# A change to a kernel

A Trainium2 kernel in Tile. Each change is traced through the code before it is run; then its result is given, and at the end why.

## The inputs

From the reference program:

~~~python
D_MODEL = 1024
BATCH = 1
SEQ = 512
DEPTH = 1
CHUNK = 64
PLE_DIM = 256
BRANCH_WIDTH = D_MODEL // 2
N_BRANCH = 4
SG_BLOCK = 128
SG_GROUPS = 4
SG_WIDTH = BRANCH_WIDTH
GLA_HEADS = 4
GLA_DK = 64
GLA_DV = BRANCH_WIDTH // GLA_HEADS
GLA_RANK = 16
GLA_TAU = 16.0
ATT_HEADS = 8
ATT_HD = BRANCH_WIDTH // ATT_HEADS
ATT_BAND = 9
MAX_REL = 256
REL_TABLE = CHUNK + MAX_REL
CONV_WIDTH = BRANCH_WIDTH
CONV_K = 31
D_FF = 4 * D_MODEL
EPS = 1e-6
NEG_INF = -1e30
IN_SPLITS = (SG_WIDTH, SG_WIDTH,
             GLA_HEADS * GLA_DK, GLA_HEADS * GLA_DK, GLA_HEADS * GLA_DV, GLA_HEADS * GLA_DV, GLA_RANK,
             ATT_HEADS * ATT_HD, ATT_HEADS * ATT_HD, ATT_HEADS * ATT_HD,
             CONV_WIDTH, CONV_WIDTH)
IN_COLS = 2 * SG_WIDTH + 2 * GLA_HEADS * GLA_DK + 2 * GLA_HEADS * GLA_DV + GLA_RANK + 3 * ATT_HEADS * ATT_HD + 2 * CONV_WIDTH
kernel_name = "hybrid_gated_branch_streaming_encoder"
_drawn_inputs = setup_inputs
def setup_inputs(seed: int = 0) -> dict:
    key = jax.random.key(seed)
    ks = iter(jax.random.split(key, 40))
    def nrm(shape, scale):
        return scale * jax.random.normal(next(ks), shape, jnp.float32)
    def gain(shape):
        return 1.0 + nrm(shape, 0.05)
    L = DEPTH
    return {
        "x": nrm((BATCH, SEQ, D_MODEL), 1.0),
        "p": nrm((DEPTH, BATCH, SEQ, PLE_DIM), 1.0),
        "norm1_g": gain((L, D_MODEL)),
        "w_in": nrm((L, D_MODEL, IN_COLS), D_MODEL ** -0.5),
        "sg_ln_g": gain((L, SG_WIDTH)),
        "sg_ln_b": nrm((L, SG_WIDTH), 0.02),
        "sg_w": nrm((L, SG_GROUPS, SG_BLOCK, SG_BLOCK), SG_BLOCK ** -0.5),
        "sg_b": 1.0 + nrm((L, SG_GROUPS, SG_BLOCK), 0.1),
        "gla_w_a2": nrm((L, GLA_RANK, GLA_HEADS * GLA_DK), GLA_RANK ** -0.5),
        "gla_b_a": nrm((L, GLA_HEADS * GLA_DK), 0.1),
        "gla_norm_g": gain((L, GLA_HEADS * GLA_DV)),
        "att_rel_bias": nrm((L, ATT_HEADS, REL_TABLE), 0.5),
        "conv_dw_w": nrm((L, CONV_K, CONV_WIDTH), CONV_K ** -0.5),
        "conv_dw_b": nrm((L, CONV_WIDTH), 0.02),
        "conv_ln_g": gain((L, CONV_WIDTH)),
        "conv_ln_b": nrm((L, CONV_WIDTH), 0.02),
        "w_branch": nrm((L, N_BRANCH, BRANCH_WIDTH, D_MODEL), BRANCH_WIDTH ** -0.5),
        "w_gate": nrm((L, N_BRANCH, D_MODEL, D_MODEL), D_MODEL ** -0.5),
        "b_gate": nrm((L, N_BRANCH, D_MODEL), 0.02),
        "w_out": nrm((L, D_MODEL, D_MODEL), D_MODEL ** -0.5),
        "norm2_g": gain((L, D_MODEL)),
        "w_ff1": nrm((L, D_MODEL, D_FF), D_MODEL ** -0.5),
        "w_ff2": nrm((L, D_FF, D_MODEL), D_FF ** -0.5),
        "norm3_g": gain((L, D_MODEL)),
        "w_ple_gate": nrm((L, D_MODEL, D_MODEL), D_MODEL ** -0.5),
        "b_ple_gate": nrm((L, D_MODEL), 0.02),
        "w_ple": nrm((L, PLE_DIM, D_MODEL), PLE_DIM ** -0.5),
        "final_g": gain((D_MODEL,)),
    }
def setup_inputs(seed=0):
    import zlib
    import numpy as np
    out = dict(_drawn_inputs(seed))
    spreads = {}
    factors = {'sg_ln_g': 4.318,
     'sg_ln_b': 21.851,
     'gla_b_a': 4.424,
     'gla_norm_g': 3.877,
     'conv_dw_b': 4.948,
     'conv_ln_g': 3.456,
     'conv_ln_b': 8.0,
     'b_gate': 8.0,
     'norm3_g': 36.272,
     'b_ple_gate': 200.0,
     'sg_b': 3.862,
     'att_rel_bias': 4.308}
    for name, (base, spread) in spreads.items():
        noise = np.random.default_rng([zlib.crc32(name.encode()), seed]).standard_normal(out[name].shape)
        drawn = base * np.exp(spread * noise) if base else spread * noise
        out[name] = __import__('jax').numpy.asarray(drawn.astype(out[name].dtype))
    for name, factor in factors.items():
        out[name] = (out[name] * factor).astype(out[name].dtype)
    return out
~~~

## The kernel

This version passes the check below. Parts that the changes do not touch are left out, as marked.

~~~python
from contextlib import ExitStack
import concourse.bass as bass
import concourse.tile as tile
from concourse import mybir
F32 = mybir.dt.float32
F32R = mybir.dt.float32r
I32 = mybir.dt.int32
AF = mybir.ActivationFunctionType
OP = mybir.AluOpType
PSUM = bass.MemoryType.PSUM
S = 512
D = 1024
BW = 512
EPS = 1e-6
NKD = D // 128
NKB = BW // 128
DFF = 4096
CONV_K = 31
SPLITS = (512, 512, 256, 256, 512, 512, 16, 512, 512, 512, 512, 512)
NAMES = ("sg_u", "sg_v", "g_q", "g_k", "g_v", "g_r", "g_a", "a_q", "a_k", "a_v", "c_a", "c_g")
COL = {}
_o = 0
for _n, _w in zip(NAMES, SPLITS):
    COL[_n] = _o
    _o += _w
VEC = {}
_o = 0
for _n, _w in (("n1", 8), ("n2", 8), ("n3", 8), ("dwb", 4), ("slg", 4), ("glag", 4), ("clg", 4), ("clb", 4),
               ("bg", 32), ("dww", 4 * CONV_K)):
    VEC[_n] = _o
    _o += _w
NVEC = _o
HALF0 = VEC["glag"]
W_SLOTS = 5
LEAD = 3
RAW = 4
FILL = 0.85
WARM = 4
E_SLOTS = 26
PAD = 16
SUMS = {"Q1": ("11",), "Q2": ("21",), "Q5": ("11", "12"), "Q6": ("11", "12", "22"), "Q7": ("12", "22"),
        "Q3": ("22",), "Q4": ("11", "12", "22", "21")}
ONTO = {"Q5": "Q1", "Q6": "Q5", "Q4": "Q6"}
ORDER = "Q1 F0 Q2 F1 Q5 F2 F3 Q6 F4 F5 Q7 F6 Q3 F7 Q4".split()
ORDER_LAST = "Q1 Q5 Q2 U0 Q6 Q3 Q7 U1 Q4".split()
MAKE = {"Q1": "s1", "Q2": "s2", "Q5": "s3", "F3": "s4", "Q6": "n22", "F5": "next a11", "Q4": "next a12"}
MAKE_LAST = {"Q1": "a12", "Q5": "s2", "Q2": "s4", "U0": "s3", "Q6": "n22"}
USES = {"Q1": "a11", "Q2": "a12", "Q5": "s1", "Q6": "s2", "Q7": "s3", "Q3": "s4", "Q4": "n22"}
GATES = ((1, 0), (1, 1), (0, 0), (0, 1), (3, 0), (3, 1))
GATE_SUMS = {"Q5": ("11", "12"), "Q1": ("11",), "Q6": ("11", "12", "22"), "Q2": ("21",), "Q7": ("12", "22"),
             "Q3": ("22",), "Q4": ("11", "12", "22", "21")}
GATE_ONTO = {"Q6": "Q5", "Q4": "Q6"}
GATE_ORDER = "Q5 Q1 B0 B1 Q6 Q2 Q3 Q7 B2 B3 Q4".split()
def gate_steps():
    out = []
    for i, e in enumerate(GATES + (None,)):
        for p in GATE_ORDER:
            if p in ("B0", "B1"):
                out.append((p, GATES[i - 1]) if i else ("S", 2 + int(p[1])))
            elif e is not None:
                out.append((p, e))
    return out
def layout():
    out = []
    loads = []
    at = {}
    def flush():
        for i in range(len(at.setdefault("done", [])), len(out)):
            at["done"].append(i)
            loads.append(((i,), out[i][-1], None))
    tok = lambda n: [("tok", "w_in", COL[n], 512, (2 * i, 2 * i + 1), 1024) for i in range(4)]
    ch = lambda n, m: ("ch", "w_in", COL[n] + 128 * m, 1024)
    out += tok("a_v")
    out += [("gka", i, 816 if i < 2 else 544) for i in range(3)]
    out += tok("g_v")
    for m in range(4):
        out += [ch("a_q", m), ch("a_k", m)]
    for m in range(4):
        out += [ch("c_g", m), ch("c_a", m)]
    out += [ch("g_q", m) for m in range(2)]
    out += [ch("g_r", m) for m in range(4)]
    def branch(n):
        for m in range(8):
            out.append(("gate", n, m, 1024))
            if m % 2 == 0:
                out.append(("br", n, m // 2, 1024))
    branch(2)
    out += tok("sg_v")
    out += [ch("sg_u", m) for m in range(2)]
    flush()
    last = {}
    blocks = {}
    for p, e in gate_steps():
        if p == "S":
            out.append(ch("sg_u", e))
            flush()
        elif p[0] == "B":
            if int(p[1]) % 2 == 0:
                out.append(("br", e[0], 2 * e[1] + int(p[1]) // 2, 1024))
                flush()
        else:
            if p == "Q5":
                for b in ("11", "12", "21", "22"):
                    blocks[b] = len(out)
                    out.append(("gblock", *e, int(b[0]) - 1, int(b[1]) - 1, 1024))
                    at["done"].append(blocks[b])
            old = GATE_ONTO.get(p)
            new = GATE_SUMS[p][len(GATE_SUMS[old]) if old else 0:]
            loads.append((tuple(blocks[b] for b in new), 1024, last[old] if old else None))
            last[p] = len(loads) - 1
    out += [("ch", "w_out", 128 * m, 1024) for m in range(8)]
    flush()
    ff1 = lambda g, m: ("ch", "w_ff1", 1024 * g + 128 * m, 1024)
    out += [ff1(0, m) for m in range(8)]
    flush()
    for g in range(4):
        blocks = {}
        for e in ("11", "12", "21", "22"):
            for h in range(2):
                blocks[e, h] = len(out)
                out.append(("ff2", g, int(e[0]) - 1, int(e[1]) - 1, h, 1024))
                at["done"].append(blocks[e, h])
        last = {}
        for e in ORDER if g < 3 else ORDER_LAST:
            if e[0] == "F":
                out.append(ff1(g + 1, int(e[1])))
                flush()
            elif e[0] == "U":
                out.append(("tok", "w_ple", 512 * int(e[1]), 512, (0, 1), 1024))
                flush()
            else:
                for h in range(2):
                    old = ONTO.get(e) if g < 3 or e != "Q5" else None
                    new = SUMS[e][len(SUMS[old]) if old else 0:]
                    loads.append((tuple(blocks[n, h] for n in new), 1024, last[old, h] if old else None))
                    last[e, h] = len(loads) - 1
    for half in range(2):
        out += [("tok", "w_ple_gate", 512 * half, 512, (2 * i, 2 * i + 1), 1024) for i in (2, 3, 0, 1)]
    flush()
    return out, loads
PIECES, LOADS = layout()
BY_DMA = {j for j, (srcs, n, onto) in enumerate(LOADS) if PIECES[srcs[0]][0] in ("gate", "br") and PIECES[srcs[0]][1] == 2
          or PIECES[srcs[0]][1:3] == ("w_in", COL["sg_v"])}
GROWN = {e[2] for e in LOADS if e[2] is not None}
def build(tc, x, w, vec, wa2, sgw, rows, rb, pt, out):
    nc = tc.nc
    PE, ACT, DVE, POOL = nc.tensor, nc.scalar, nc.vector, nc.gpsimd
    ctx = ExitStack()
    gpool = ctx.enter_context(tc.tile_pool(name="sb", bufs=1, reuse_waits="tile"))
    ppool = ctx.enter_context(tc.tile_pool(name="ps", bufs=1, space=PSUM))
    ctx.enter_context(tc.manual_schedule())
    early = ExitStack()
    epool = early.enter_context(tc.tile_pool(name="early", bufs=1, reuse_waits="tile"))
    attention = ExitStack()
    apool = attention.enter_context(tc.tile_pool(name="attention", bufs=1, reuse_waits="tile"))
    cnt = [0]
    cost = {"pe": 0.0, "dve": 0.0}
    def name(p):
        cnt[0] += 1
        return f"{p}{cnt[0]}"
    def U(dt=F32):
        return epool.tile([128, 512], dt, tag="u", bufs=E_SLOTS, name=name("u"))
    def X(dt=F32R):
        return gpool.tile([128, 512], dt, tag="x", bufs=16, name=name("x"))
    def H(dt=F32):
        return gpool.tile([128, 512], dt, tag="h", bufs=8, name=name("h"))
    def V():
        return gpool.tile([128, 512], F32, tag="v", bufs=3, name=name("v"))
    def bank():
        return ppool.tile([128, 512], F32, tag="bank", bufs=8, name=name("b"))
    def small(n):
        return gpool.tile([128, n], F32, tag=f"s{n}", bufs=8, name=name("s"))
    def size(ap):
        n = 1
        for d in ap.shape[1:]:
            n *= d
        return n
    def tt(o, a, b, op):
        cost["dve"] += 125 + 1.095 * size(o)
        return DVE.tensor_tensor(o, a, b, op=op)
    def stt(o, a, s, b, op0, op1):
        cost["dve"] += (125 if isinstance(s, float) else 190) + 1.095 * size(o)
        return DVE.scalar_tensor_tensor(o, a, s, b, op0=op0, op1=op1)
    def ts(o, a, s1, s2, op0, op1=None):
        cost["dve"] += 125 + 0.83 * size(o)
        if op1 is None:
            return DVE.tensor_scalar(o, a, s1, None, op0=op0)
        return DVE.tensor_scalar(o, a, s1, s2, op0=op0, op1=op1)
    def copy(o, a, **k):
        return ACT.activation(o, a, AF.Copy, **k)
    def mm(o, l, r, start, stop, **k):
        n = max(size(r), 256)
        cost["pe"] += n / 2.4 * (1 if r.dtype == F32R else 4) + 13
        PE.matmul(o, l, r, start=start, stop=stop, **k)
    def transpose(o, i):
        cost["pe"] += 110
        PE.transpose(o, i, ident)
    def split(src, slot=None):
        hi, lo = (slot or U)(F32R), (slot or U)(F32R)
        copy(hi, src)
        tt(lo, src, hi.bitcast(F32), OP.subtract)
        return hi, lo
    def splits(srcs):
        his, los = [X() for _ in srcs], [X() for _ in srcs]
        for hi, src in zip(his, srcs):
            copy(hi, src)
        for hi, lo, src in zip(his, los, srcs):
            tt(lo, src, hi.bitcast(F32), OP.subtract)
        return list(zip(his, los))
    def col(n, i):
        return vecs[:, VEC[n] + i:VEC[n] + i + 1]
    ident = gpool.tile([128, 128], F32, name="ident")
    later = gpool.tile([128, 128], F32, name="later")
    jp = gpool.tile([128, 128], I32, name="jp")
    mean = gpool.tile([128, 128], F32, name="mean")
    ind = gpool.tile([128, 2], F32, name="ind")
    ones = gpool.tile([128, 1], F32, name="ones")
    mhalf = gpool.tile([128, 16], F32, name="mhalf")
    vecs = gpool.tile([128, NVEC], F32, name="vecs")
    sq3 = gpool.tile([128, 2, 4], F32, name="sq3")
    gpool.tile([128, PAD], F32, name="pad")
    warm = U()
    raws, parts, grown = {}, {}, {}
    late = {}
    state = {"dma": 0, "split": 0}
    def load_piece():
        j = state["dma"]
        if j >= len(LOADS):
            return
        srcs, n, onto = LOADS[j]
        if onto is None:
            if j in GROWN:
                t = late["pool"].tile([128, 1024], F32, tag="grow", bufs=late["grow"], name=name("grow"))
            else:
                t = gpool.tile([128, 1024], F32, tag="raw", bufs=RAW, name=name("raw"))
            for a, b in ((0, 512), (512, n)) if j == 0 else ((0, n),):
                nc.sync.dma_start(t[:, a:b], w[srcs[0], :, a:b])
            srcs = srcs[1:]
        else:
# ... lines 240 to 246 left out
    def split_piece(between=None):
# ... lines 248 to 250 left out
        hi = gpool.tile([128, 1024], F32R, tag="wh", bufs=W_SLOTS, name=name("wh"))
        lo = gpool.tile([128, 1024], F32R, tag="wl", bufs=W_SLOTS, name=name("wl"))
# ... lines 253 to 261 left out
                tt(lo[:, a:b], t[:, a:b], hi[:, a:b].bitcast(F32), OP.subtract)
        parts[j] = (hi, lo)
        state["split"] += 1
        while state["dma"] < min(state["split"] + RAW, len(LOADS)) and (LOADS[state["dma"]][2] or 0) < state["split"]:
            load_piece()
    def prefetch(last, lead, most=2):
        k = 0
        while state["split"] < len(LOADS) and state["split"] <= last + lead:
            if state["split"] > last and k >= most:
                break
            split_piece()
            k += 1
    side = []
    filler = []
    def advance(point="start"):
        for e in list(side):
            if e[2] != point:
                continue
            if e[1] > 0:
                e[1] -= 1
                continue
            try:
                r = next(e[0])
                e[1:] = (0, r) if isinstance(r, str) else (r or 0, "start")
            except StopIteration:
                side.remove(e)
    def start(g, wait=0, first=False):
        side.insert(0 if first else len(side), [g, wait, "start"])
    def fill():
        while filler and cost["dve"] < FILL * cost["pe"]:
            try:
                next(filler[0])
            except StopIteration:
                filler.pop(0)
    now = [None]
    def middle():
        advance("mid")
        prefetch(*now[0])
    def step(last, mms, evac, own=True, lead=LEAD):
        prefetch(last, 0)
        now[0] = (last, lead)
        advance()
        b = bank() if own else None
        mms(b)
        fill()
        if evac is not None:
            evac(b)
        return b
    def tok_steps(key, pieces, xs, nw, after, counts=None, lead=LEAD):
        bs = [bank() for _ in range(4)]
        k0 = 0
        for i in range(pieces):
            n = counts[i] if counts else 2
            def mms(_, i=i, n=n, k0=k0):
                for k in range(n):
                    if k == n // 2:
                        middle()
                    for tb in range(4):
                        tok_mm(bs[tb][:, :nw], base[key] + i, k, tb, xs[k0 + k], nw, k0 + k == 0, k0 + k == NKD - 1)
            step(base[key] + i, mms, None, own=False, lead=lead)
            k0 += n
        for tb in range(4):
            after(tb, bs[tb])
    def ch_mm(b, j, xs, c0=0, width=128):
        hi, lo = parts[j]
        n = len(xs)
        sl = lambda t, k: t[:, k * width + c0:k * width + c0 + 128]
        seq = []
        for k in range(n - 1):
            seq += [(hi, k, 0), (hi, k, 1)]
        seq += [(lo, k, 0) for k in range(n - 1)]
        seq += [(hi, n - 1, 0), (hi, n - 1, 1), (lo, n - 1, 0)]
        for i, (t, k, q) in enumerate(seq):
            if i == len(seq) // 2:
                middle()
            mm(b, sl(t, k), xs[k][q], i == 0, i == len(seq) - 1)
    def tok_mm(o, j, i, tb, xk, nw, first, last, c0=0, cn=None):
        hi, lo = parts[j]
        c = slice(i * nw + c0, i * nw + c0 + (cn or nw))
        t = slice(tb * 128, tb * 128 + 128)
        mm(o, xk[0][:, t], hi[:, c], first, False)
        mm(o, xk[0][:, t], lo[:, c], False, False)
        mm(o, xk[1][:, t], hi[:, c], False, last)
    def power(ms, n):
        r = small(n)
        POOL.tensor_tensor(r, ms, mhalf[:, :n], op=OP.pow)
        return r
    def token_stats(b, ss, n=4, c0=0):
        for tb in range(4):
            mm(b[:, c0 + tb:c0 + tb + 1], ss[:, tb * 128:tb * 128 + 128], ones, True, True)
    def spread(r, c0=0):
        b = bank()
        for tb in range(4):
            transpose(b[:, tb * 128:tb * 128 + 128], r[:, c0 + tb:c0 + tb + 1].to_broadcast([128, 128]))
        return b
    def row(i):
        t = U()
        nc.sync.dma_start(t, bass.AP(tensor=rows.tensor, offset=rows.offset + i * 512, ap=[[0, 128], [1, 512]]))
        return t
    POOL.iota(jp, pattern=[[1, 128]], base=0, channel_multiplier=-1)
    DVE.memset(warm, 0.0)
    ACT.activation(ones, warm[:, 0:1], AF.Exp)
    DVE.memset(ones, 1.0)
    xs_raw = []
    def load_x():
        t = H()
        nc.sync.dma_start(t, x[len(xs_raw)])
        xs_raw.append(t)
    load_x()
    nc.sync.dma_start(vecs, vec)
    load_piece()
    load_x()
    load_x()
    load_piece()
    load_x()
    load_x()
    load_piece()
    load_x()
    load_x()
    load_x()
    load_piece()
    b = bank()
    for i in range(WARM):
        PE.matmul(b[:, 0:256], warm[:, 0:128], warm[:, 0:256], start=True, stop=True)
    DVE.tensor_scalar(ident, jp, 0.0, None, op0=OP.is_equal)
    DVE.memset(mhalf, -0.5)
    base = {}
    j = 0
    for key, n in (("a_v", 4), ("gka", 3), ("g_v", 4), ("qk", 8), ("conv", 8), ("g_q", 2), ("g_r", 4), ("br2", 12),
                   ("sg_v", 4), ("sg_u", 2)):
        base[key] = j
        j += n
    for p, e in gate_steps():
        if p not in ("B1", "B3"):
            base[p, e] = j
            j += 1
    for key, n in (("w_out", 8), ("ff", 8)):
        base[key] = j
        j += n
    for g in range(4):
        for e in ORDER if g < 3 else ORDER_LAST:
            base[e, g] = j
            j += 2 if e[0] == "Q" else 1
    for key in ("ple0", "ple1"):
        base[key] = j
        j += 4
    assert j == len(LOADS)
    ss = None
    xg = []
    vb = [bank() for _ in range(4)]
    xn = []
    st = {}
    for k in range(NKD):
        def scaled(k=k):
            hi, lo = U(F32R), U(F32R)
            copy(hi, xs_raw[k], scale=col("n1", k))
            stt(lo, xs_raw[k], col("n1", k), hi.bitcast(F32), OP.mult, OP.subtract)
            xg.append((hi, lo))
        if k == 0:
            scaled()
        if k % 2 == 0 or k > 4:
            split_piece(scaled if k > 4 else None)
        if k and k <= 4 or k > 4 and len(xg) == k:
            scaled()
        sq = U()
        ACT.activation(sq, xs_raw[k], AF.Square)
        if ss is None:
            ss = sq
        else:
            n_ = U()
            POOL.tensor_tensor(n_, ss, sq, op=OP.add)
            ss = n_
        if k == NKD - 1:
            b = bank()
            token_stats(b, ss)
            ms = small(4)
            ts(ms, b[:, 0:4], 1.0 / D, EPS, OP.mult, OP.add)
            r1 = power(ms, 4)
        for tb in range(4):
            tok_mm(vb[tb], k // 2, k % 2, tb, xg[k], 512, k == 0, k == NKD - 1)
        if k == NKD - 2:
            DVE.memset(ind, 0.0)
            DVE.memset(ind[0:64, 0:1], 1.0 / 16)
            DVE.memset(ind[64:128, 1:2], 1.0 / 16)
            DVE.memset(mean, 1.0 / BW)
            DVE.tensor_scalar(later, jp, 0.0, 1.0 / 16, op0=OP.is_lt, op1=OP.mult)
            DVE.memset(later[64:128, 0:64], 0.0)
            ts(vecs[:, HALF0:], vecs[:, HALF0:], 0.5, None, OP.mult)
    av = []
    for tb in range(4):
        av.append([])
        for i in range(2):
            t = U(F32R)
            v = t.rearrange("p (h q d) -> p h q d", h=4, q=2)
            src = vb[tb][:, i * 256:i * 256 + 256].rearrange("p (h d) -> p h d", h=4)
            copy(v[:, :, 0], src, scale=r1[:, tb:tb + 1])
            stt(v[:, :, 1], src, r1[:, tb:tb + 1], v[:, :, 0].bitcast(F32), OP.mult, OP.subtract)
            av[tb].append(t)
    def normalise():
        b = spread(r1)
        r1b = U()
        copy(r1b, b)
        yield
        for k in range(0, NKD, 2):
            ts_ = [U(), U()]
            for i in range(2):
                stt(ts_[i], xs_raw[k + i], col("n1", k + i), r1b, OP.mult, OP.mult)
            xn.extend(splits(ts_))
            yield
    wa2t = U()[0:33, 0:256]
    nc.sync.dma_start(wa2t, wa2)
    pads = []
    gk, gv, gq, gs, yb = [], [], [], [], [None] * 4
    alr = epool.tile([128, 64], F32, name="alr")
    def gla():
        b = bank()
        for tb in range(4):
            transpose(b[0:16, tb * 128:tb * 128 + 128], alr[:, tb * 16:tb * 16 + 16])
        at = U()
        POOL.memset(at[0:32], 0.0)
        copy(at[0:16], b[0:16])
        POOL.memset(at[32:33], 1.0)
        yield
        la = []
        for i in range(2):
            z = bank()
            for q in range(2):
                tb = 2 * i + q
                mm(z[:, q * 256:q * 256 + 256], at[0:33, tb * 128:tb * 128 + 128], wa2t, True, True)
            la.append(z)
        es = []
        for i in range(2):
            e = U()
            ACT.activation(e, la[i], AF.Abs)
            es.append(e)
        for e in es:
            ACT.activation(e, e, AF.Exp, scale=-1.0)
        for i in range(2):
            ACT.activation(es[i], es[i], AF.Ln, bias=1.0)
            stt(es[i], la[i], 0.0, es[i], OP.min, OP.subtract)
        la = es
        yield 1
        kd = []
        tot = bank()
        for i in range(2):
            b = bank()
            mm(b, later, la[i], True, True)
            e = U()
            ACT.activation(e, b, AF.Exp)
            tt(e, e, gk[i], OP.mult)
            kd.append(e)
        for tb in range(4):
            for pr in range(2):
                c = pr * 8 + tb * 2
                mm(tot[:, c:c + 2], la[tb // 2][:, (tb % 2) * 256 + pr * 128:(tb % 2) * 256 + pr * 128 + 128],
                   ind, True, True)
        dec = small(16)
        ACT.activation(dec, tot[:, 0:16], AF.Exp)
        yield 1
        while not pads:
            yield
        sts = []
        for c in range(8):
            tb, r0 = c // 2, 64 * (c % 2)
            b = bank()
            s = U()
            qq = [slice(pr * 256, pr * 256 + 256) for pr in range(2)]
            for pr, q in enumerate(qq):
                mm(b[:, q], kd[tb // 2][r0:r0 + 64, (tb % 2) * 256 + pr * 128:(tb % 2) * 256 + pr * 128 + 128],
                   gv[tb][r0:r0 + 64, q], True, True)
            for pr, q in enumerate(qq):
                if c:
                    stt(s[:, q], sts[-1][:, q], dec[:, pr * 8 + c:pr * 8 + c + 1], b[:, q], OP.mult, OP.add)
                else:
                    copy(s[:, q], b[:, q])
            sts.append(s)
            if c % 2:
                yield
        while len(gs) < 4:
            yield
        on = []
        for tb in range(4):
            o = [bank(), bank()]
            for c in (2 * tb, 2 * tb + 1):
                for h in range(4):
                    pr, r0 = h // 2, 64 * (h % 2)
                    mm(o[h % 2][64 * (c % 2):64 * (c % 2) + 64, pr * 128:pr * 128 + 128],
                       gq[pr][r0:r0 + 64, c * 64:c * 64 + 64],
                       sts[c][r0:r0 + 64, pr * 256 + (h % 2) * 128:pr * 256 + (h % 2) * 128 + 128], True, True)
            q, t = U(), U()
            ms = small(4)
            for i in range(2):
                ACT.activation(q[:, i * 256:i * 256 + 256], o[i][:, :256], AF.Square)
            cost["dve"] += 600
            DVE.tensor_reduce(ms, q.rearrange("p (h e) -> p h e", h=4), axis=mybir.AxisListType.X, op=OP.add)
            ts(ms, ms, 1.0 / 128, EPS, OP.mult, OP.add)
            r = power(ms, 4)
            for i in range(2):
                tt(t[:, i * 256:i * 256 + 256].rearrange("p (h e) -> p h e", h=2),
                   o[i][:, :256].rearrange("p (h e) -> p h e", h=2),
                   r[:, 2 * i:2 * i + 2, None].to_broadcast([128, 2, 128]), OP.mult)
            on.append(t)
            yield
        yield 1
        for h in range(4):
            b = bank()
            for tb in range(4):
                transpose(b[:, tb * 128:tb * 128 + 128], on[tb][:, ((h % 2) * 2 + h // 2) * 128:][:, :128])
            y = U()
            stt(y, b, col("glag", h), gs[h], OP.mult, OP.mult)
            yb[h] = split(y, H)
            if h % 2:
                yield
    start(normalise(), 0)
    def after(tb, b):
        if tb % 2 == 0:
            gk.append(H())
        copy(gk[-1][:, (tb % 2) * 256:(tb % 2) * 256 + 256], b[:, 0:256], scale=r1[:, tb:tb + 1])
        copy(alr[:, tb * 16:tb * 16 + 16], b[:, 256:272], scale=r1[:, tb:tb + 1])
    tok_steps("gka", 3, xg, 272, after, (3, 3, 2))
    start(gla(), 1, True)
    def after(tb, b):
        t = H()
        copy(t, b, scale=r1[:, tb:tb + 1])
        gv.append(t)
    tok_steps("g_v", 4, xg, 512, after)
    xg = xs_raw = None
    qs, ks_, ysum, yc = {}, {}, {}, [None] * 4
    order = (3, 2, 0, 1)
    at_q = {3: (0, 0), 2: (1, 0), 0: (1, 384), 1: (2, 0)}
    at_k = {0: (0, 0), 1: (1, 0), 3: (1, 384), 2: (2, 0)}
    def rel_load(h):
        m = V()
        nc.sync.dma_start(m, bass.AP(tensor=rb.tensor, offset=rb.offset + h * 639, ap=[[1, 128], [1, 512]]))
        rels[h] = m
    rels = {}
    for h in range(2):
        rel_load(h)
    def stacked(b, scale):
        t = apool.tile([128, 2, 512], F32R, tag="stack", bufs=6, name=name("stack"))
        for i in range(2):
            copy(t[0:64, i], b[64 * i:64 * i + 64], scale=scale)
        for i in range(2):
            stt(t[64:128, i], b[64 * i:64 * i + 64], scale, t[0:64, i].bitcast(F32), OP.mult, OP.subtract)
        return t
    def swapped(s):
        t = apool.tile([128, 2, 512], F32R, tag="stack", bufs=6, name=name("stack"))
        POOL.dma_start(t[0:64], s[64:128])
        POOL.dma_start(t[64:128], s[0:64])
        return t
    def head(h):
        hp, r0 = divmod(h, 2)
        r0 *= 64
        if h < 6:
            rel_load(h + 2)
        yield "mid"
        rel = rels.pop(h)
        POOL.memset(rel[0:64, 0:64], -1e30)
        q1, q2, k1 = (t[:, h % 2] for t in (*qs[hp], ks_[hp]))
        p = [U() for _ in range(3)]
        mx, nmx, sm, rc = small(4), small(4), small(4), small(4)
        sc = [bank() for _ in range(3)]
        def rows_of(t, b_):
            i, c = at_q[b_]
            return t[i][:, c:c + 128 * (b_ + 1)]
        for b_ in order:
            o = rows_of(sc, b_)
            n = 128 * (b_ + 1)
            tq = slice(b_ * 128, b_ * 128 + 128)
            mm(o, q1[:, tq], k1[:, 0:n], True, False)
            mm(o, q2[:, tq], k1[:, 0:n], False, True)
        for b_ in order:
            n = 128 * (b_ + 1)
            cost["dve"] += 80 + 1.05 * n
            DVE.tensor_tensor_reduce(out=rows_of(p, b_), in0=rows_of(sc, b_), in1=rel[:, 0:n][:, ::-1],
                                     scale=1.0, scalar=-3e38, op0=OP.add, op1=OP.max,
                                     accum_out=mx[:, b_:b_ + 1])
        ts(nmx, mx, -1.0, None, OP.mult)
        yield
        for b_ in order:
            pb = rows_of(p, b_)
            ACT.activation(pb, pb, AF.Exp, bias=nmx[:, b_:b_ + 1], accum_out=sm[:, b_:b_ + 1])
        yield "mid"
        DVE.reciprocal(rc, sm)
        for b_ in order:
            pb = rows_of(p, b_)
            ts(pb, pb, rc[:, b_:b_ + 1], None, OP.mult)
        yield
        tp = [bank() for _ in range(3)]
        for jb in (0, 1, 3, 2):
            i, c = at_k[jb]
            for b_ in range(jb, 4):
                transpose(tp[i][:, c + (b_ - jb) * 128:c + (b_ - jb) * 128 + 128],
                          rows_of(p, b_)[:, jb * 128:jb * 128 + 128])
        th, tl = [], []
        for i, n in ((0, 512), (1, 512), (2, 256)):
            hi, lo = U(F32R), U(F32R)
            copy(hi[:, :n], tp[i][:, :n])
            tt(lo[:, :n], tp[i][:, :n], hi[:, :n].bitcast(F32), OP.subtract)
            th.append(hi)
            tl.append(lo)
        yield
        o = bank()
        for jb in range(4):
            i, c = at_k[jb]
            n = 512 - 128 * jb
            v = av[jb][h // 4][:, (h % 4) * 128:(h % 4) * 128 + 128]
            dst = o[:, 128 * jb:512]
            mm(dst, v, th[i][:, c:c + n], jb == 0, False)
            mm(dst, v, tl[i][:, c:c + n], False, jb == 3)
# ... lines 672 to 681 left out
        def evac_q(b, hp=hp):
            t = stacked(b, 0.125)
            qs[hp] = (t, swapped(t))
        def evac_k(b, hp=hp):
            ks_[hp] = stacked(b, 1.0)
            start(head(2 * hp), 0)
            start(head(2 * hp + 1), 1)
# ... lines 689 to 691 left out
    def pair_split(pair, out):
        his, los = [U(F32R) for _ in pair], [U(F32R) for _ in pair]
        for hi, t in zip(his, pair):
            copy(hi, t)
        yield
        for hi, lo, t in zip(his, los, pair):
            tt(lo, t, hi.bitcast(F32), OP.subtract)
        out.extend(zip(his, los))
    acc = [None] * 4
    yd = []
    def taps():
        for t in range(CONV_K):
            for m in range(4):
                src = pads[m][:, t:t + 512]
                wc = vecs[:, VEC["dww"] + m * CONV_K + t:VEC["dww"] + m * CONV_K + t + 1]
                if t == 0:
                    acc[m] = U()
                    ts(acc[m], src, wc, col("dwb", m), OP.mult, OP.add)
                else:
                    stt(acc[m], src, wc, acc[m], OP.mult, OP.add)
                yield
        start(conv_norm(), 0)
# ... lines 714 to 758 left out
    for m in range(4):
        hold = {}
        def evac_g(b, hold=hold):
            t = U()
            ACT.activation(t, b, AF.Tanh, scale=0.5)
            hold["t"] = t
        def evac_a(b, hold=hold, m=m):
            t = epool.tile([128, 544], F32, name=f"pad{m}")
            DVE.memset(t[:, 0:CONV_K - 1], 0.0)
            stt(t[:, CONV_K - 1:CONV_K - 1 + 512], hold["t"], 1.0, b, OP.add, OP.mult)
            pads.append(t)
            if m == 3:
                filler.append(taps())
                cost["pe"] = cost["dve"] = 0.0
# ... lines 773 to 776 left out
        def evac(b):
            t = H()
            copy(t, b, scale=0.125)
            gq.append(t)
# ... lines 781 to 783 left out
        def evac(b):
            t = U()
            ACT.activation(t, b, AF.Tanh, scale=0.5)
            stt(t, t, 1.0, b, OP.add, OP.mult)
            gs.append(t)
# ... lines 789 to 791 left out
    def wait_for(ready):
        while side and not ready():
            advance()
            advance("mid")
    def merge(m, th, b, last=False):
        if merged[m] is None:
            merged[m] = U()
            stt(merged[m], th, 1.0, b, OP.add, OP.mult)
        else:
            stt(th, th, 1.0, b, OP.add, OP.mult)
            tt(merged[m], merged[m], th, OP.add)
        if last:
            hi, lo = U(F32R), U(F32R)
            copy(hi, merged[m], scale=0.5)
            stt(lo, merged[m], 0.5, hi.bitcast(F32), OP.mult, OP.subtract)
            merged[m] = (hi, lo)
    def gate_tanh(o, i, n, m):
        ACT.activation(o, i, AF.Tanh, scale=0.5, bias=col("bg", n * 8 + m))
    def branch(n, key, ys):
        j = base[key]
        for m in range(8):
            gj = j + (m // 2) * 3 + (0 if m % 2 == 0 else 2)
            bj = j + (m // 2) * 3 + 1
            gb = step(max(gj, bj), lambda b, gj=gj: ch_mm(b, gj, xn), None)
            def evac(b, m=m, gb=gb):
                th = U()
                gate_tanh(th, gb, n, m)
                merge(m, th, b)
            step(max(gj, bj), lambda b, bj=bj, m=m: ch_mm(b, bj, ys, c0=(m % 2) * 128, width=256), evac)
    wait_for(lambda: yc[3] is not None)
    attention.close()
    mpool = late["pool"] = early.enter_context(tc.tile_pool(name="gates", bufs=1, reuse_waits="tile"))
# ... lines 824 to 826 left out
    def quarter(i, k, q, f):
        return xn[4 * k + f][q][:, 256 * i:256 * i + 256]
    def combine():
        def parts_of(n, src):
            t = mpool.tile([128, 2, 4, 256], F32R, name=n)
            for h in range(2):
                copy(t[:, 0, 2 * h:2 * h + 2], src[h])
            yield "mid"
            for h in range(2):
                tt(t[:, 1, 2 * h:2 * h + 2], src[h], t[:, 0, 2 * h:2 * h + 2].bitcast(F32), OP.subtract)
            yield
            xsum[n] = [[t[:, q, f] for q in range(2)] for f in range(4)]
        va = [t.rearrange("p (k t) -> p k t", k=2) for t in x4]
        vt = mpool.tile([128, 2, 512], F32, tag="gb", bufs=1, name=name("vb"))
        vb = [vt[:, h].rearrange("p (k t) -> p k t", k=2) for h in range(2)]
        def add(v, f, i, k, op):
            o = v[f // 2][:, f % 2]
            for q in range(2):
                tt(o, o, quarter(i, k, q, f).bitcast(F32), op)
        def difference(v, f, a, b):
            o = v[f // 2][:, f % 2]
            tt(o, quarter(*a, 0, f).bitcast(F32), quarter(*b, 0, f).bitcast(F32), OP.subtract)
            tt(o, o, quarter(*a, 1, f).bitcast(F32), OP.add)
            tt(o, o, quarter(*b, 1, f).bitcast(F32), OP.subtract)
# ... lines 851 to 865 left out
    def last_sum():
        for f in range(4):
            copy(quarter(1, 0, 0, f), x4[f // 2][:, 256 * (f % 2):256 * (f % 2) + 256])
        yield "mid"
        for f in range(4):
            tt(quarter(1, 0, 1, f), x4[f // 2][:, 256 * (f % 2):256 * (f % 2) + 256],
               quarter(1, 0, 0, f).bitcast(F32), OP.subtract)
        xsum["s4"] = [[quarter(1, 0, q, f) for q in range(2)] for f in range(4)]
# ... lines 874 to 880 left out
    def sg_norm(tb, t):
        bs, ag, sh = small(6), small(2), small(1)
        DVE.bn_stats(bs, t)
        DVE.bn_aggr(ag, bs)
        ts(sh, ag[:, 1:2], EPS, None, OP.add)
        r = power(sh, 1)
        yield
        ts(t, t, ag[:, 0:1], r, OP.subtract, OP.mult)
    def sg_bias():
        yield 1
        b = bank()
        for g in range(4):
            mm(b[:, g * 128:g * 128 + 128], rowt[0][:, g * 128:g * 128 + 128], sgt[:, g, :], True, True)
        tt(rowt[1], rowt[1], b, OP.add)
# ... lines 895 to 909 left out
    def after(tb, b):
        t = U()
        ACT.activation(t, b, AF.Gelu_apprx_tanh)
        vn.append(t)
        start(sg_norm(tb, t), tb)
    start(sg_bias(), 0)
    tok_steps("sg_v", 4, xn, 512, after)
    def sg_u(m, j):
        def evac(b):
            t = U()
            ACT.activation(t, b, AF.Gelu_apprx_tanh)
            su.append(t)
            if m == 3:
                start(sg_mix(), 0)
                start(last_sum(), 0, True)
        step(j, lambda b: ch_mm(b, j, xn), evac)
# ... lines 926 to 930 left out
    def load_residual():
        for m in range(8):
            t = H()
            nc.sync.dma_start(t, x[m])
            xr.append(t)
            yield
# ... lines 937 to 941 left out
    def gate_product(p, e):
# ... lines 943 to 959 left out
        def evac(_):
            b = gb[bk]
            b2 = b.rearrange("p (m t) -> p m t", m=2)
            if p == "Q1":
                ga[e] = mpool.tile([128, 2, 512], F32, tag="ga", bufs=2, name=name("ga"))
                copy(ga[e][:, :, 0:256], b2)
            elif p == "Q5":
                gc[e] = mpool.tile([128, 2, 512], F32, tag="gb", bufs=1, name=name("gb"))
# ... lines 968 to 987 left out
    def branch_product(m, e):
        n, u = e
        j = base[f"B{m // 2 * 2}", e]
        if m == 2 and u == 0:
            wait_for(done[n])
        th = (ga, gc)[m // 2][e][:, m % 2]
        step(j, lambda b: ch_mm(b, j, ys_of[n], c0=(m % 2) * 128, width=256),
             lambda b: merge(4 * u + m, th, b, last=n == 3))
# ... lines 996 to 1006 left out
    def add_square(t):
        q = U() if ssq["s"] is not None else V()
        ACT.activation(q, t, AF.Square)
        if ssq["s"] is None:
            ssq["s"] = q
        else:
            tt(ssq["s"], ssq["s"], q, OP.add)
    def scaled_split(t, g):
        hi, lo = X(), X()
        copy(hi, t, scale=g)
        stt(lo, t, g, hi.bitcast(F32), OP.mult, OP.subtract)
        return hi, lo
    for m in range(8):
        def evac(b, m=m):
            h = xr[m]
            tt(h, h, b, OP.add)
            hg.append(scaled_split(h, col("n2", m)))
            hs.append(h)
            add_square(h)
# ... lines 1026 to 1033 left out
    lpool = late["pool"] = ctx.enter_context(tc.tile_pool(name="late", bufs=1, reuse_waits="tile"))
    rn = {}
    def norm_stats():
        b = bank()
        token_stats(b, ssq["s"])
        ms = small(4)
        ts(ms, b[:, 0:4], 1.0 / D, EPS, OP.mult, OP.add)
        r = power(ms, 4)
        ssq["s"] = None
        yield
        b = spread(r)
        t = V()
        copy(t, b)
        rn["n2"] = t
    start(norm_stats(), 1)
    held = []
    act = {}
    def ff_evac(b, g, m):
        held.append((b, g, m))
        if "n2" in rn:
            while held:
                ff_one(*held.pop(0))
    def ff_one(b, g, m):
        if m % 4 == 0:
            act[g, m // 4] = lpool.tile([128, 4, 512], F32, tag="act", bufs=3, name=name("act"))
        a = act[g, m // 4][:, m % 4]
        stt(a, b, 0.0, rn["n2"], OP.max, OP.mult)
        ACT.activation(a, a, AF.Square)
    ht = {}
    def to_tokens():
        for half in range(2):
            for tb in range(4):
                b = bank()
                for k in range(4):
                    transpose(b[:, k * 128:k * 128 + 128], hs[half * 4 + k][:, tb * 128:tb * 128 + 128])
                t = ht[tb, half] = lpool.tile([128, 512], F32, tag="ht", bufs=8, name=name("ht"))
                copy(t, b)
                yield
        hs.clear()
    combos = {}
    def block(g, i, k):
        return act[g, k][:, :, 256 * i:256 * i + 256]
    def make(g, n):
# ... lines 1077 to 1083 left out
        else:
            if n in ("s1", "s3"):
                combos[n] = lpool.tile([128, 4, 256], F32, tag=n, bufs=1, name=name(n))
# ... lines 1087 to 1095 left out
        t = lpool.tile([128, 2, 4, 256], F32R, tag="combo", bufs=4, name=name("combo"))
# ... lines 1097 to 1107 left out
    CHAIN = {"Q1": 1, "Q2": 1, "Q5": 3, "Q3": 3, "Q6": 2, "Q7": 2, "Q4": 2}
    first_q = {}
    def add_to(tb, half, b, op=OP.add):
        tt(ht[tb, half], ht[tb, half], b, op)
    def spread_q1(i, t):
        add_to(i, 1, t, OP.subtract)
        add_to(2 + i, 1, t, OP.subtract)
        add_to(2 + i, 0, t)
# ... lines 1116 to 1176 left out
    def embedding(half):
        j = base[f"U{half}", 3]
        t = lpool.tile([128, 4, 512], F32, tag="act", bufs=3, name=name("act"))
        bs = [bank() for _ in range(4)]
        def mms(_):
            for tb in range(4):
                if tb == 2:
                    middle()
                for k in range(2):
                    tok_mm(bs[tb], j, k, tb, ptt[k], 512, k == 0, k == 1)
                copy(t[:, tb], bs[tb])
                ups[tb, half] = t[:, tb]
        step(j, mms, None, own=False)
    hg3 = [None] * 8
    def to_channels(k):
        b = bank()
        for tb in range(4):
            transpose(b[:, tb * 128:tb * 128 + 128], ht[tb, k // 4][:, (k % 4) * 128:(k % 4) * 128 + 128])
        hg3[k] = scaled_split(b, col("n3", k))
    def squares(half):
        for tb in range(4):
            q = V()
            ACT.activation(q, ht[tb, half], AF.Square, accum_out=sq3[:, half, tb:tb + 1])
# ... lines 1200 to 1231 left out
    def gate_stats():
        ms = small(4)
        tt(ms, sq3[:, 0], sq3[:, 1], OP.add)
        ts(ms, ms, 1.0 / D, EPS, OP.mult, OP.add)
        rn["n3"] = power(ms, 4)
# ... lines 1237 to 1239 left out
    zt = [lpool.tile([128, 4, 512], F32, tag="combo", bufs=4, name=name("z")) for _ in range(2)]
    def gate(tb, half, b, c=slice(0, 512)):
        z = zs[tb, half] = zt[half][:, tb, c]
        stt(z, b[:, c], rn["n3"][:, tb:tb + 1], rowp[half][:, c], OP.mult, OP.add)
        ACT.activation(z, z, AF.Tanh, scale=0.5)
    def embed(tb, half, c=slice(0, 512)):
        z = zs.pop((tb, half))
        stt(z, z, 1.0, ups[tb, half][:, c], OP.add, OP.mult)
        h = ht[tb, half][:, c]
        stt(h, z, 0.5, h, OP.mult, OP.add)
        a = small(1)
        ACT.activation(z, h, AF.Square, accum_out=a)
        return a
    rms = {}
    def add_sum(tb, a, last=False):
        e = small(1)
        ts(e, a, 1.0 / D, sums.get(tb, EPS), OP.mult, OP.add)
        sums[tb] = e
        if last:
            rms[tb] = power(e, 1)
    def send(tb, half, c):
        nc.sync.dma_start(out[0, tb * 128:tb * 128 + 128, half * 512 + c.start:half * 512 + c.stop], ht[tb, half][:, c])
    def gained(tb, half, c=slice(0, 512)):
        tt(ht[tb, half][:, c], ht[tb, half][:, c], rowp[2 + half][:, c], OP.mult)
    def finish(tb, half, c=slice(0, 512), gain=True):
        o = ht[tb, half][:, c]
        if gain:
            stt(o, o, rms[tb], rowp[2 + half][:, c], OP.mult, OP.mult)
        else:
            copy(o, o, scale=rms[tb])
        send(tb, half, c)
    late_k = (4, 5, 6, 7, 0, 1, 2, 3)
    def channels():
        for i in range(0, 4, 2):
            to_channels(i)
            to_channels(i + 1)
            yield
# ... lines 1277 to 1279 left out
        def mms(_, i=i):
            for q in range(2):
                if q:
                    middle()
                for tb in range(4):
                    tok_mm(bs[tb], base["ple0"] + i, q, tb, hg3[late_k[2 * i + q]], 512, i + q == 0, i + q == 4 and q == 1)
# ... lines 1286 to 1289 left out
    def second(tb, b, c0=0, cn=512):
        for k in range(NKD):
            if cn == 512 and k == NKD // 2:
                middle()
            tok_mm(b[:, c0:c0 + cn], base["ple1"] + k // 2, k % 2, tb, hg3[late_k[k]], 512, k == 0, k == NKD - 1, c0, cn)
# ... lines 1295 to 1330 left out
def kernel(**inputs):
# ... lines 1332 to 1338 left out
    def parts_first(m):
        return m.reshape(-1, 128, m.shape[1]).transpose(1, 0, 2)
# ... lines 1341 to 1384 left out
    args = [nc.dram_tensor(k, v.shape, F32, kind="ExternalInput").ap() for k, v in arrays.items()]
    args.append(nc.dram_tensor("out", (1, S, D), F32, kind="ExternalOutput").ap())
# ... lines 1387 to 1391 left out
~~~

## The check

Each version is built for the chip and then run in the instruction-level simulator with its race detector on. The run must end, and the outputs must be finite and agree with the reference within bounds. A version can fail by a data race, a semaphore race, a deadlock, NaN or inf, wrong values, a read of memory that it has not written, or a refusal by the build. The simulator fills memory that was never written with NaN and refuses most reads of bytes that still belong to an earlier tile. Tile gives a tile its slot at its first write; tiles of one tag take their slots in the order in which the code first writes them, while other ready work may be reordered; a deadlock over slots is found when the kernel is built.

## Change 1, to the kernel above

~~~diff
--- before.py
+++ after.py
@@ -459,7 +459,7 @@
             av[tb].append(t)
     def normalise():
         b = spread(r1)
-        r1b = U()
+        r1b = V()
         copy(r1b, b)
         yield
         for k in range(0, NKD, 2):
@@ -468,7 +468,7 @@
                 stt(ts_[i], xs_raw[k + i], col("n1", k + i), r1b, OP.mult, OP.mult)
             xn.extend(splits(ts_))
             yield
-    wa2t = U()[0:33, 0:256]
+    wa2t = V()[0:33, 0:256]
     nc.sync.dma_start(wa2t, wa2)
     pads = []
     gk, gv, gq, gs, yb = [], [], [], [], [None] * 4
~~~

### Trace

1. Hunk 1: `r1b` in `normalise` moves from tag "u" (`epool`, 26 slots) to tag "v" (`gpool`, 3 slots). Shape stays [128,512] F32. Hunk 2: `wa2t` makes the same move and is still sliced `[0:33, 0:256]`. No PSUM bank, index or explicit semaphore changes.

2. Space and legality. `V()` already reserves three 2 KiB slots per partition and "u" still reserves 26, so no pool grows. `copy(r1b, b)` is a ScalarE read of PSUM into SBUF. `stt(ts_[i], xs_raw[k + i], col("n1", k + i), r1b, ...)` has SBUF inputs that all start at partition 0. `mm(..., at[0:33, ...], wa2t, True, True)` has both operands starting at partition 0, in F32. All are as legal as before.

3. Order of first writes in tag "v". `start(normalise(), 0)` only appends a generator, so its body has not run. The DMA into `wa2t` is written first: v1 = wa2t. The first `advance()` in "gka" then runs `copy(r1b, b)`: v2 = r1b. After "g_v", the loop `for h in range(2): rel_load(h)` writes v3 = rel 0 and v4 = rel 1. Only v4 needs a slot given back.

4. Is r1b still wanted when v4 or v5 comes? The entry is [g, 0, "start"] and bare yields resume at the next start point. gka step 0 runs the spread and copy; step 1 runs k=0; step 2 runs k=2. g_v step 0 runs k=4; step 1 runs k=6, the last `stt` with r1b. g_v step 2 meets StopIteration. So every r1b read is written before `rel_load(0)`.

5. Is wa2t still wanted? `start(gla(), 1, True)` comes after gka. g_v step 0 takes the wait from 1 to 0; step 1 runs the alr transposes and builds `at`; step 2 runs the four `mm(z[...], at..., wa2t, ...)` and reaches `yield 1`. g_v has pieces 0 to 3, so these matmuls precede the rel loads by a whole step. The later `gla` chunks name `later`, `ind`, `gv` and `sts`, never wa2t.

6. Could the rel 1 DMA land over wa2t while TensorE is still reading? The reuse is within one tag, and Tile makes the new writer wait for all accessors of the old tile. The four PE reads are accessors of the old tile, so that wait exists. The older DMA into wa2t finished before those matmuls, and they precede v4.

7. Can that wait close a cycle? `rel_load(1)` sits on the sync queue and holds back later weight loads. What it waits for is PE work of g_v step 2 or DVE work of g_v step 1, using g_v pieces loaded earlier in program order. The wait points backwards only: delay at most.

8. The heads. `head(h)` writes rel h+2 in its first chunk, then pops rel h. For h=0 the rels 0, 1 and 2 are live: three slots, with wa2t and r1b both gone. A middle trip, h=3, loads rel 5 while rels 3 and 4 are held; rel 2 must go back, as before the change. For h=6 and 7 nothing loads. From rel 2 on, the demand equals the old one. Later users (`x4`, `add_square`, `norm_stats`, `squares`) come long after. The hidden parts of head and conv_norm cannot be checked, but they run after both moved tiles are dead.

9. Contents. r1b is written whole by `copy(r1b, b)` from a bank that `spread` fills with four 128-column transposes. wa2t is read only in the 33×256 region that its DMA writes. rel tiles are written 128×512 by their DMA, so leftovers from wa2t's slot are not seen. `POOL.memset(rel[0:64, 0:64], -1e30)` follows that DMA on the same tile.

10. Tag "u" loses two allocations, one of them live from before gka to g_v step 2. No U tile gains a reader or a longer life, so peak demand on the 26 slots can only fall. Long-lived tiles such as `av` are untouched.

11. Values are unchanged: same engines, dtypes and operation order. The riskiest new access is the rel 1 DMA into a slot held by wa2t or r1b; it closes because `rel_load(h)` is written after `tok_steps("g_v", 4, xg, 512, after)`, whose steps 1 and 2 hold the last reads. No fault was found; the forecast is a pass.

Verdict before the run: it passes the check (chance of passing: 93 in 100).

### Result

The version passed the check. It also gave the right result on a Trainium2 chip.

## Why change 1 passed

A near version deadlocked:

~~~text
DeadlockException: Deadlock detected!
Tile u79_357 (needed by I-358, InstDMACopy from kernel.py::472) is waiting for a slot of tag 'u' of pool 'early' (bufs=24); all of that tag's slots are held by u19_121, u20_122, u25_147, u26_148, u32_173, u33_174, u36_193, u37_194, u43_219, u44_220, u49_241, u50_242, u56_267, u57_268, u63_300, u64_301, u71_333, u72_336, u73_339, u74_342, u75_345, u76_348, u77_351, u78_354.
If the tiles on a line above must be live at the same time, raise bufs= for their tag or give some of them another tag.
  line 1387, in kernel: with tile.TileContext(nc) as tc:
~~~

From that version to this one:

~~~diff
--- before.py
+++ after.py
@@ -37,5 +37,5 @@
 FILL = 0.85
 WARM = 4
-E_SLOTS = 24
+E_SLOTS = 26
 PAD = 16
 SUMS = {"Q1": ("11",), "Q2": ("21",), "Q5": ("11", "12"), "Q6": ("11", "12", "22"), "Q7": ("12", "22"),
@@ -460,5 +460,5 @@
     def normalise():
         b = spread(r1)
-        r1b = U()
+        r1b = V()
         copy(r1b, b)
         yield
@@ -469,5 +469,5 @@
             xn.extend(splits(ts_))
             yield
-    wa2t = U()[0:33, 0:256]
+    wa2t = V()[0:33, 0:256]
     nc.sync.dma_start(wa2t, wa2)
     pads = []
~~~

Before the `gka` steps, tag "u" holds 24 live tiles: eight `xg` hi/lo pairs (16) and eight `av` tiles. The near run's message lists exactly 24 holders, with `u79_357`, the DMA into `wa2t`, waiting. With 24 slots and `wa2t = U()`, nothing was free.

The message does not name the rest of the cycle. A likely one runs as follows. `r1b`'s first write comes behind `wa2t` in the tag, so `copy(r1b, b)` stalls ScalarE. The hi copies of later weight pieces queue behind it. Those pieces feed the `g_v` matmuls, which hold the last reads of `xg`.

Here `E_SLOTS = 26` and `V()` put both tiles outside that full set, leaving two "u" slots for the first `ts_` pair. The kernel before the change was protected by `E_SLOTS = 26` alone: 24 plus `wa2t` and `r1b`. The `V()` edit with 24 slots was not run.

The new risk is the three-slot tag "v": `wa2t`, `r1b` and rel 0 fill it, and rel 1 needs a slot back. `rel_load(h)` is written after `tok_steps("g_v", 4, xg, 512, after)`, whose steps 1 and 2 contain the last reads of `r1b` and `wa2t`. The deciding rule, from the Tile behaviour stated with the check, is that a slot is taken at first write and must be released by work that does not depend on the waiter.

The trace in hindsight. The forecast was right. Steps 3 to 5 decided it: first writes in tag "v" run `wa2t`, `r1b`, rel 0, rel 1, and the last reads of both moved tiles fall in `g_v` steps 1 and 2, before rel 1. Recounted, these hold. Step 10 argued that "u" demand only falls without counting the 24 tiles held; the near message supplies that count. Step 7 did not follow the "u" waits of the `ts_` tiles; with two slots free they do not obstruct it. Step 8 rested partly on left-out lines of `head` and `conv_norm`; the passing build settles the slot doubt, and the chip run gave the right values.

To carry over. When a tile moves to another tag of few slots, list that tag's first writes in program order and check that the last reads of the moved tiles are written before the first write that needs a slot back, by work that does not wait on that write; count the old tag's live tiles too.
